# Transformer layer: retention, paged block attention, memory attention, gates, two feed-forwards

A Trainium2 kernel in raw Bass, and a series of changes to it. Each change is traced through the code, then its result is given.

The kernel runs one transformer layer over 256 prompt tokens and 8 decode samples, with each engine given its own instruction stream and ordered only by hand-placed semaphores. Weights arrive through `raw`; ACT and DVE split them into high and low parts in `splitH` and `splitL`, and PE multiplies them into two sets of four PSUM banks, which `set_free[c]` hands back. Retention states pass through two buffers `state[p]`: Pool loads them, ACT scales and stores them, DVE updates them and PE reads them. Decode attention streams cache pages through four slots of `K.kv`, with `kv_full[s]` and `kv_used[s]` counting loads and releases. Many tensors are placed at explicit SBUF offsets, so later phases wait on counts of earlier ones before they begin.

## The inputs

The reference program's inputs, by name, type and shape:

~~~text
x_prompt: float32 [1, 256, 2048]
x_sample: float32 [8, 1, 2048]
mem_prompt: float32 [1, 256, 2048]
cache_k: float32 [1, 80, 128, 8, 128]
cache_v: float32 [1, 80, 128, 8, 128]
cache_mem_k: float32 [1, 8, 256, 4, 256]
cache_mem_v: float32 [1, 8, 256, 4, 256]
state_ret: float32 [1, 8, 4, 256, 256]
page_table: int32 [8, 8]
t5_table: float32 [32, 8]
ffn1_norm: float32 [1, 2048]
ffn1_w1: float32 [1, 2048, 5632]
ffn1_w3: float32 [1, 2048, 5632]
ffn1_w2: float32 [1, 5632, 2048]
mix_norm: float32 [1, 2048]
mem_norm: float32 [1, 2048]
w_in: float32 [1, 2048, 8192]
w_mem_kv: float32 [1, 2048, 2048]
w_gate: float32 [1, 2048, 6144]
b_gate: float32 [1, 6144]
w_br_moba: float32 [1, 1024, 2048]
w_br_ret: float32 [1, 1024, 2048]
w_br_mem: float32 [1, 1024, 2048]
w_out: float32 [1, 2048, 2048]
ffn2_norm: float32 [1, 2048]
ffn2_w1: float32 [1, 2048, 5632]
ffn2_w3: float32 [1, 2048, 5632]
ffn2_w2: float32 [1, 5632, 2048]
final_norm: float32 [2048]
~~~

## The kernel

This version passes the check below. Parts that the changes do not touch are left out, as marked.

~~~python
import numpy as np
import concourse.bass as bass
import concourse.mybir as mybir
F32 = mybir.dt.float32
F32R = mybir.dt.float32r
I32 = mybir.dt.int32
ALU = mybir.AluOpType
ACT = mybir.ActivationFunctionType
AX = mybir.AxisListType
P = 128
D_MODEL, SEQ, DEC, PAST, PAGE = 2048, 256, 8, 1024, 128
A_HEADS, A_DH, MOBA_BLOCK, MOBA_TOPK, T5_BUCKETS, T5_MAX_DIST = 8, 128, 256, 3, 32, 128
R_HEADS, R_DK, R_DV, ROPE_BASE = 4, 256, 256, 10000.0
M_HEADS, M_DH, N_MEM = 4, 256, 256
BR_W = 1024
D_FF, EPS, NEG_INF = 5632, 1e-6, -1e30
N = SEQ + DEC
KT = D_MODEL // P
BT = BR_W // P
UK, UC = 8, 256
NPAGES = PAST // PAGE
N_BLOCKS = PAST // MOBA_BLOCK
HID = 16
FFN_BLOCKS = [(0, 16), (16, 16), (32, 12)]
B_MEM = 0
B_FFN1 = B_MEM + 2
FFN_BODIES = sum(n // 4 + 2 for _, n in FFN_BLOCKS)
B_IN = B_FFN1 + FFN_BODIES
B_IN_R, B_IN_A, B_IN_M = B_IN, B_IN + 4, B_IN + 7
B_GATE = B_IN + 8
B_OUT = B_GATE + 12
B_FFN2 = B_OUT + 2
B_END = B_FFN2 + FFN_BODIES
C_QA, C_QR, C_QM = 0, 3 * BR_W, 7 * BR_W
GAMMA = [1.0 - 2.0 ** (-5 - h) for h in range(R_HEADS)]
CONSTS = ["ident", "cos", "sin", "decay", "kdecay", "bucket_prompt", "bucket_decode"]
def t5_bucket(n):
    exact = T5_BUCKETS // 2
    nf = np.maximum(n, 1).astype(np.float32)
    large = exact + (np.log(nf / exact) / np.float32(np.log(T5_MAX_DIST / exact))
                     * (T5_BUCKETS - exact)).astype(np.int32)
    return np.where(n < exact, n, np.minimum(large, T5_BUCKETS - 1))
# ... lines 43 to 64 left out
def build(nc, d, o, sem, PS, block):
    base = -(-nc.sbuf_base // 64) * 64
    def at(name, shape, offset, dt=F32):
        return nc.alloc_sbuf_tensor_at(name, [P, *shape], dt, offset=base + offset)
    ROWT = N * 4
    A_X = 0
    A_H = A_X + KT * ROWT
    A_HID = A_H + 2 * KT * ROWT
    A_RAW = A_HID + 2 * HID * ROWT
    A_SPLIT = A_RAW + 4 * UK * UC * 4
    A_EV = A_SPLIT + 4 * UK * UC * 4
    A_SMALL = A_EV + 8 * ROWT
    A_MID = A_SMALL + 1856
# ... lines 78 to 85 left out
    EV = at("EV", [8, N], A_EV)
    off = A_SMALL
    def small(name, shape, dt=F32):
        nonlocal off
        t = at(name, shape, off, dt)
        off += -(-int(np.prod(shape)) * 4 // 32) * 32
        assert off <= A_MID
        return t
# ... lines 94 to 98 left out
    TAIL = A_MID + 48128
# ... lines 100 to 102 left out
    MX = small("MX", [2, 2, 2])
# ... lines 104 to 114 left out
    HB = A_HID + 2 * BT * ROWT
# ... lines 116 to 145 left out
    AD = A_MID + 16384
    kvA = at("kvA", [4, BR_W], A_MID)
    qBA = at("qBA", [2, BR_W], AD)
    SMALL_D = A_MID + 3 * T8 + 8192 + 12288
# ... lines 150 to 152 left out
    DEC_A = A_MID + 3 * T8
# ... lines 154 to 167 left out
    t5row = at("t5row", [2 * SEQ], A_EV + 5184)
    def dec_tiles(kind, where, pages, heads):
        w = DEC * pages * heads * 4
        t = {n: at(f"{kind}_{n}", [DEC, pages, heads], where + k * w) for k, n in enumerate(("S", "L"))}
# ... lines 172 to 182 left out
    DA = dec_tiles("A", DEC_A, NPAGES, A_HEADS)
    DM = dec_tiles("M", A_EV, 2, M_HEADS)
    scratch = {n: nc.dram_tensor(f"scratch_{n}", list(s), F32, kind="Internal").ap() for n, s in {
# ... lines 186 to 227 left out
    def turn(name, srcs, rows, width, dest):
        turns.append((name, srcs, rows, width, dest))
# ... lines 230 to 239 left out
    def turn_tokens(name, src, dest):
        for tt in range(2):
            for g in range(2):
                turn(name, [(src[:, 4 * g + k, tt * P:(tt + 1) * P], k) for k in range(4)], P, P,
                     dest[:, tt, g * 512:(g + 1) * 512].rearrange("p (a c) -> p a c", a=4))
    def turn_samples(name, src, dest):
        for g in range(2):
            turn(name, [(src[:, 4 * g + k, SEQ:N], k) for k in range(4)], DEC, P,
                 dest[g * 512:(g + 1) * 512])
# ... lines 249 to 253 left out
        def __init__(self, t, *ix):
            self.t, self.ix = t, ix
        def __getitem__(self, cols):
            return self.t[(slice(0, DEC), *self.ix, cols)].rearrange("p (a c) -> p a c", a=4)
# ... lines 258 to 274 left out
    def turns_of(name):
        return [(q, t) for q, t in enumerate(turns) if t[0] == name]
    def turns_until(name):
        return turns_of(name)[-1][0] + 1
    def pe_turns(pe, name):
        for q, (_, srcs, rows_out, width, _) in turns_of(name):
            if q >= 2:
                pe.wait_ge(turn_out, q - 1)
            for src, block in srcs:
                n = src.shape[0]
                last = nc.tensor.transpose(PS[0:rows_out, q % 2, block * width:(block + 1) * width],
                                           src, ident[0:n, 0:n])
            last.then_inc(turned, 1)
    def act_turns(act, name):
        for q, (_, srcs, rows_out, width, dest) in turns_of(name):
            act.wait_ge(turned, q + 1)
            nc.scalar.activation(dest, PS[0:rows_out, q % 2, 0:len(srcs) * width].rearrange(
                "p (a c) -> p a c", a=len(srcs)), ACT.Copy).then_inc(turn_out, 1)
    def wait_count(eng, s, n):
        if not (isinstance(n, int) and n <= 0):
            eng.wait_ge(s, n)
    def first_apart(eng, n, body):
        body(0)
        with eng.Fori(1, n) as i:
            body(i)
    def sp_unit(sp, B, c, u, src):
        if not (isinstance(B, int) and B == 0 and c == 0):
            sp.wait_ge(split_ready, 8 * B + 4 * c + u - 3)
        nk = src.shape[0] // P
        sp.dma_start(raw[:, u, 0:nk, :], src.rearrange("(k p) c -> p k c", p=P)).then_inc(raw_full[u], 16)
    def sp_wide(sp, B, W, col):
        for c in range(2):
            for u in range(4):
                sp_unit(sp, B, c, u, W[(u % 2) * UK * P:(u % 2 + 1) * UK * P,
                                       bass.ds(col + 512 * c + UC * (u // 2), UC)])
    def sp_ffn(sp, B0, w1, w3, w2):
        B = B0
        for t0, n in FFN_BLOCKS:
            with sp.Fori(0, n // 4) as i:
                for c in range(2):
                    for u in range(4):
                        W = w1 if u < 2 else w3
                        sp_unit(sp, i + B, c, u, W[(u % 2) * UK * P:(u % 2 + 1) * UK * P,
                                                   bass.ds(i * 512 + (t0 * P + UC * c), UC)])
            B += n // 4
            nk = n // 2
            with sp.Fori(0, 2) as i:
                for c in range(2):
                    for u in range(4):
# ... lines 324 to 327 left out
    def sp_gates(sp):
        with sp.Fori(0, 4) as i:
            for s in range(6):
                b, c, br = s // 2, s % 2, s % 3
                col = i * 512 + UC * (s // 3)
                for u in range(4):
# ... lines 334 to 338 left out
                    sp_unit(sp, i * 3 + (B_GATE + b), c, u, src)
    def act_split(act, B, c, u, nk=UK):
        act.wait_ge(raw_full[u], 32 * B + 16 * (c + 1))
        if not (isinstance(B, int) and B == 0 and c == 0 and u < 2):
            act.wait_ge(unit_used, 8 * B + 4 * c + u - 1)
        nc.scalar.activation(splitH[:, u % 2, 0:nk, :], raw[:, u, 0:nk, :], ACT.Copy).then_inc(hi_ready, 1)
    def dve_split(dve, B, c, u, nk=UK):
        dve.wait_ge(hi_ready, 8 * B + 4 * c + u + 1)
        nc.vector.tensor_tensor(splitL[:, u % 2, 0:nk, :], raw[:, u, 0:nk, :],
                                splitH[:, u % 2, 0:nk, :].bitcast(F32), ALU.subtract).then_inc(split_ready, 1)
    def split_body(split, eng, B, evac, nks=(8, 8, 8, 8), last=False):
        for c in range(2):
            split(eng, B, c, 2, nks[2])
            split(eng, B, c, 3, nks[3])
            if not (last and c == 1):
                nB, n_c = (B, 1) if c == 0 else (B + 1, 0)
                split(eng, nB, n_c, 0)
                split(eng, nB, n_c, 1)
            evac(B, c)
    def pe_unit(pe, B, c, u, rhs, tiles, n, start, stop):
        H, L = rhs
        pe.wait_ge(split_ready, 8 * B + 4 * c + u + 1)
        for m in range(2):
            out = PS[:, 4 * c + 2 * (u // 2) + m, 0:n]
            for j, k in enumerate(tiles):
                w_hi = splitH[:, u % 2, j, m * P:(m + 1) * P]
                w_lo = splitL[:, u % 2, j, m * P:(m + 1) * P]
                first, final = start and j == 0, stop and j == len(tiles) - 1
                nc.tensor.matmul(out, w_hi, H[:, k, 0:n], start=first, stop=False)
                nc.tensor.matmul(out, w_hi, L[:, k, 0:n], start=False, stop=False)
                last = nc.tensor.matmul(out, w_lo, H[:, k, 0:n], start=False, stop=final)
        last.then_inc(unit_used, 1)
    def pe_step_free(pe, B, c):
        wait_count(pe, set_free[c], B)
    def pe_drained(pe, B):
        pe.wait_ge(set_free[0], B)
        pe.wait_ge(set_free[1], B)
    def pe_wide(pe, B, rhs, n=N, nk=UK):
        for c in range(2):
            pe_step_free(pe, B, c)
            for u in range(4):
                pe_unit(pe, B, c, u, rhs, range((u % 2) * nk, (u % 2 + 1) * nk), n, u % 2 == 0, u % 2 == 1)
    def pe_ffn(pe, B0):
        B = B0
        for _, n in FFN_BLOCKS:
            pe_drained(pe, B)
            with pe.Fori(0, n // 4) as i:
                pe_wide(pe, i + B, (hH, hL))
            B += n // 4
            pe_drained(pe, B)
            with pe.Fori(0, 2) as i:
                pe_wide(pe, i + B, (hidH, hidL), nk=n // 2)
            B += 2
    def pe_gates(pe):
        with pe.Fori(0, 4) as i:
            for s in range(6):
                B, c = i * 3 + (B_GATE + s // 2), s % 2
                pe_step_free(pe, B, c)
                o_br = ((oaH, oaL), (orH, orL), (omH, omL))[s % 3]
                for u in range(4):
                    if u < 2:
                        pe_unit(pe, B, c, u, (hH, hL), range(u * UK, (u + 1) * UK), N, u == 0, u == 1)
                    else:
                        pe_unit(pe, B, c, u, o_br, range((u - 2) * 4, (u - 1) * 4), N, u == 2, u == 3)
    def step_made(eng, B, c):
        eng.wait_ge(unit_used, 8 * B + 4 * c + 4)
    def ffn_evac_act(act, up0, B0, i):
        def evac(B, c):
            step_made(act, B, c)
            nc.scalar.activation(EV[:, 2 * c:2 * c + 2, :], PS[:, 4 * c:4 * c + 2, 0:N],
                                 ACT.Silu).then_inc(silu_ready, 1)
        return evac
    def ffn_up_evac_dve(dve, up0, i):
        def evac(B, c):
# ... lines 413 to 421 left out
            nc.vector.tensor_tensor(hidL[:, bass.ds(i * 4 + 2 * c, 2), :], prod, hi.bitcast(F32),
                                    ALU.subtract).then_inc(set_free[c], 1)
        return evac
    def add_evac_dve(dve, i, scale):
        def evac(B, c):
            step_made(dve, B, c)
            x4 = xT[:, bass.ds(i * 8 + 4 * c, 4), :]
            nc.vector.scalar_tensor_tensor(x4, PS[:, 4 * c:4 * c + 4, 0:N], scale, x4,
                                           ALU.mult, ALU.add).then_inc(set_free[c], 1)
        return evac
    def none(B, c):
        pass
    FFN_UPS = 2 * sum(n // 4 for _, n in FFN_BLOCKS)
    def split_ffn(split, eng, B0, which, final):
        B, ups = B0, which * FFN_UPS
        on_act = split is act_split
# ... lines 438 to 449 left out
    NORMS = {"mem": 0, "ffn1": 1, "mix": 2, "ffn2": 3, "final": 4}
    def norm_args(name):
        return {"mem": (memT, N_MEM, G_MEM), "ffn1": (xT, N, G_FFN1), "mix": (xT, N, G_MIX),
                "ffn2": (xT, N, G_FFN2), "final": (xT, N, G_FINAL)}[name]
    def act_norm(act, name):
        src, n, _ = norm_args(name)
        q = NORMS[name]
        for r in range(4):
            if 4 * q + r >= 2:
                act.wait_ge(sq_used, 4 * q + r - 1)
            nc.scalar.activation(EV[:, 4 * (r % 2):4 * (r % 2) + 4, 0:n], src[:, 4 * r:4 * r + 4, 0:n],
                                 ACT.Square).then_inc(sq_ready, 1)
        act.wait_ge(ms_ready, q + 1)
        nc.scalar.activation(rt[:, 0:n], rs[:, 0:n], ACT.Sqrt).then_inc(sqrt_ready, 1)
    def pe_norm(pe, name):
        _, n, _ = norm_args(name)
        q = NORMS[name]
        for r in range(4):
            pe.wait_ge(sq_ready, 4 * q + r + 1)
            for k in range(4):
                last = nc.tensor.matmul(PS[:, 7, 0:n], ones[:, :], EV[:, 4 * (r % 2) + k, 0:n],
                                        start=r == 0 and k == 0, stop=r == 3 and k == 3)
            last.then_inc(sq_used, 1)
    def refine(link, y, m, t):
        link(nc.vector.tensor_tensor(t, y, y, ALU.mult))
        link(nc.vector.scalar_tensor_tensor(t, t, -0.5, m, ALU.mult, ALU.mult))
        link(nc.vector.scalar_tensor_tensor(y, t, 1.5, y, ALU.add, ALU.mult))
# ... lines 477 to 500 left out
        def att(h):
            if h >= 2:
                pe.wait_ge(att_sb, h - 1)
            for jt in range(2):
                for dt in range(2):
                    last = nc.tensor.matmul(PS[:, 2 + h % 2, jt * SEQ + jt * P:(jt + 1) * SEQ],
                                            krT[:, 2 * h + dt, jt * P:(jt + 1) * P],
                                            qrT[:, 2 * h + dt, jt * P:SEQ], start=dt == 0, stop=dt == 1)
            last.then_inc(att_ps, 1)
# ... lines 510 to 548 left out
    def dve_retention(dve, link):
        def att(h):
            dve.wait_ge(att_ps, h + 1)
            nc.vector.tensor_tensor(attb[:, h % 2, 0, :], PS[:, 2 + h % 2, 0:SEQ], decay[:, h, 0:SEQ], ALU.mult)
            nc.vector.tensor_tensor(attb[:, h % 2, 1, P:SEQ], PS[:, 2 + h % 2, SEQ + P:2 * SEQ],
                                    decay[:, h, SEQ:SEQ + P], ALU.mult).then_inc(att_sb, 1)
        att(0)
        for h in range(R_HEADS):
            for jt in range(2):
                kk = krTok[:, jt, h * R_DK:(h + 1) * R_DK]
                last = nc.vector.tensor_scalar(kk, kk, kdecay[:, h, jt:jt + 1], None, ALU.mult)
            last.then_inc(kd_ready, 1)
            if h + 1 < R_HEADS:
                if h >= 1:
                    dve.wait_ge(o_ps, h)
                att(h + 1)
            dve.wait_ge(ms_ps, h + 1)
            nc.vector.tensor_scalar(rs[:, 0:SEQ], PS[:, 5, 0:SEQ], 1.0 / R_DV, EPS, ALU.mult,
                                    ALU.add).then_inc(r_var, 1)
            dve.wait_ge(r_sqrt, h + 1)
            y = ry[:, 0:SEQ]
            link(nc.vector.reciprocal(y, rt[:, 0:SEQ]))
            refine(link, y, rs[:, 0:SEQ], rt[:, 0:SEQ])
            for et in range(2):
                t = sqb[:, h % 2, et, :]
                link(nc.vector.tensor_tensor(t, PS[:, 4, et * SEQ:(et + 1) * SEQ], y, ALU.mult))
                link(nc.vector.tensor_tensor(t, t, grT[:, 2 * h + et, 0:SEQ], ALU.mult))
                link(nc.vector.tensor_copy(orH[:, 2 * h + et, 0:SEQ], t))
                last = nc.vector.tensor_tensor(orL[:, 2 * h + et, 0:SEQ], t,
                                               orH[:, 2 * h + et, 0:SEQ].bitcast(F32), ALU.subtract)
            last.then_inc(r_done, 1)
    def pool_states(pool):
        def body(i):
            for p in range(2):
                b = i * 2 + p
                wait_count(pool, s_back[p], i * 16)
                wait_count(pool, s_read, i * 2)
                pool.dma_start(state[p][:, :, :, :], d["state_ret"][bass.ds(b, 1), :, :, :].rearrange(
                    "a h (t p) e -> p (a h) t e", p=P)).then_inc(s_in[p], 16)
                pool.dma_start(vB[:, p, :], scratch["vr"][bass.ds(b, 1), :].to_broadcast([P, BR_W])
                               ).then_inc(vb_in[p], 16)
        first_apart(pool, DEC // 2, body)
    def act_states(act):
        with act.Fori(0, DEC // 2) as i:
            for p in range(2):
                act.wait_ge(s_in[p], i * 16 + 16)
                for h in range(R_HEADS):
                    last = nc.scalar.activation(state[p][:, h, :, :], state[p][:, h, :, :], ACT.Copy,
                                                scale=GAMMA[h])
                last.then_inc(s_scaled, 1)
            for p in range(2):
                act.wait_ge(s_new, i * 2 + (p + 1))
                act.dma_start(o["ret_state_sample"][bass.ds(i * 2 + p, 1), :, :, :].rearrange(
                    "a h (t p) e -> p (a h) t e", p=P), state[p][:, :, :, :]).then_inc(s_back[p], 16)
    def dve_states(dve):
        with dve.Fori(0, DEC // 2) as i:
            for p in range(2):
                dve.wait_ge(s_scaled, i * 2 + (p + 1))
                dve.wait_ge(vb_in[p], i * 16 + 16)
                for h in range(R_HEADS):
                    for dt in range(2):
                        s = state[p][:, h, dt, :]
                        last = nc.vector.scalar_tensor_tensor(
                            s, vB[:, p, h * R_DV:(h + 1) * R_DV],
                            krT[:, 2 * h + dt, bass.ds(i * 2 + (SEQ + p), 1)], s, ALU.mult, ALU.add)
                last.then_inc(s_new, 1)
            for p in range(2):
                dve.wait_ge(s_read, i * 2 + (p + 1))
                nc.vector.tensor_copy(orS[:, :, bass.ds(i * 2 + p, 1)],
                                      PS[:, p, 0:BT].rearrange("p (a c) -> p a c", c=1)).then_inc(os_out, 1)
    def pe_states(pe):
        def body(i):
            for p in range(2):
                pe.wait_ge(s_new, i * 2 + (p + 1))
                wait_count(pe, os_out, i * 2)
                for h in range(R_HEADS):
                    for et in range(2):
                        for dt in range(2):
                            last = nc.tensor.matmul(
                                PS[:, p, 2 * h + et:2 * h + et + 1], state[p][:, h, dt, et * P:(et + 1) * P],
                                qrT[:, 2 * h + dt, bass.ds(i * 2 + (SEQ + p), 1)],
                                start=dt == 0, stop=dt == 1)
                last.then_inc(s_read, 1)
        first_apart(pe, DEC // 2, body)
    class Kind:
        def __init__(self, name, heads, dt, et, causal, qT, kT, vtok, oH, oL, scale, q0):
            self.name, self.heads, self.dt, self.et, self.causal = name, heads, dt, et, causal
            self.qT, self.kT, self.vtok, self.oH, self.oL, self.scale = qT, kT, vtok, oH, oL, scale
            self.q0 = q0
        def keys(self, it):
            return P * (it + 1) if self.causal else SEQ
    KA = Kind("A", A_HEADS, 1, 1, True, qaT, kaT, vaTok, oaH, oaL, A_DH ** -0.5, 0)
    KM = Kind("M", M_HEADS, 2, 2, False, qmT, mkT, mvTok, omH, omL, M_DH ** -0.5, A_HEADS)
    def pe_attend(pe, K):
        def scores(h):
            q = K.q0 + h
            if q >= 2:
                pe.wait_ge(a_p, q - 1)
            for it in range(2):
                for dt in range(K.dt):
                    last = nc.tensor.matmul(PS[:, q % 2, it * SEQ:it * SEQ + K.keys(it)],
                                            K.qT[:, K.dt * h + dt, it * P:(it + 1) * P],
                                            K.kT[:, K.dt * h + dt, 0:K.keys(it)],
                                            start=dt == 0, stop=dt == K.dt - 1)
            last.then_inc(a_s, 1)
        def rest(h):
# ... lines 655 to 666 left out
            for et in range(K.et):
                c0 = (h * K.et + et) * P
                for jt in range(2):
                    i0 = jt * P if K.causal else 0
                    last = nc.tensor.matmul(PS[:, 4 + q % 2, et * SEQ + i0:(et + 1) * SEQ],
                                            K.vtok[:, jt, c0:c0 + P], attb[:, q % 2, jt, i0:SEQ],
# ... lines 673 to 679 left out
    def dve_attend(dve, link, K):
        def soft(h):
            q = K.q0 + h
            dve.wait_ge(a_s, q + 1)
            if q >= 2:
                dve.wait_ge(a_pt, q - 1)
            if K.causal:
                dve.wait_ge(bias_in[h % 2], 32 * (h // 2 + 1))
            for it in range(2):
                n = K.keys(it)
                s, ps = sqb[:, q % 2, it, 0:n], PS[:, q % 2, it * SEQ:it * SEQ + n]
                if K.causal:
                    last = nc.vector.scalar_tensor_tensor(s, ps, K.scale, bias[:, h % 2, it, 0:n],
                                                          ALU.mult, ALU.add)
                else:
                    last = nc.vector.tensor_scalar(s, ps, K.scale, None, ALU.mult)
            last.then_inc(a_p, 1)
# ... lines 697 to 703 left out
        def norm(h):
            q = K.q0 + h
            dve.wait_ge(a_exp, q + 1)
            link(nc.vector.reciprocal(MX[:, q % 2, 1, :], MX[:, q % 2, 1, :]))
            for it in range(2):
                s = sqb[:, q % 2, it, 0:K.keys(it)]
                last = nc.vector.tensor_scalar(s, s, MX[:, q % 2, 1, it:it + 1], None, ALU.mult)
            last.then_inc(a_norm, 1)
        def lo(h):
            q = K.q0 + h
            dve.wait_ge(a_hi, q + 1)
            t = slice(K.et * h, K.et * (h + 1))
            nc.vector.tensor_tensor(K.oL[:, t, 0:SEQ], PS[:, 4 + q % 2, 0:K.et * SEQ].rearrange(
                "p (a c) -> p a c", a=K.et), K.oH[:, t, 0:SEQ].bitcast(F32), ALU.subtract).then_inc(a_lo, 1)
# ... lines 718 to 724 left out
        def exps(h):
            q = K.q0 + h
            act.wait_ge(a_max, q + 1)
            for it in range(2):
                s = sqb[:, q % 2, it, 0:K.keys(it)]
                last = nc.scalar.activation(s, s, ACT.Exp, bias=MX[:, q % 2, 0, it:it + 1],
                                            accum_out=MX[:, q % 2, 1, it:it + 1])
            last.then_inc(a_exp, 1)
# ... lines 733 to 744 left out
        def hi(h):
            q = K.q0 + h
            act.wait_ge(a_o, q + 1)
            nc.scalar.activation(K.oH[:, K.et * h:K.et * (h + 1), 0:SEQ], PS[:, 4 + q % 2, 0:K.et * SEQ].rearrange(
                "p (a c) -> p a c", a=K.et), ACT.Copy).then_inc(a_hi, 1)
# ... lines 750 to 755 left out
    class Decode:
        def __init__(self, name, pages, heads, kv, qB, t, qscr, base, scale, oT, oL):
            self.name, self.pages, self.heads, self.kv, self.qB, self.t = name, pages, heads, kv, qB, t
            self.qscr, self.base, self.scale, self.oH, self.oL = qscr, base, scale, oT, oL
            self.dh = BR_W // heads
            self.et = self.dh // P
            self.q = 0 if name == "A" else 1
    DKA = Decode("A", NPAGES, A_HEADS, kvA, qBA, DA, "qa", 0, A_DH ** -0.5, oaH, oaL)
    DKM = Decode("M", 2, M_HEADS, kvM, qBM, DM, "qm", 2 * DEC * NPAGES, M_DH ** -0.5, omH, omL)
    def pool_decode(pool, K, values):
        def body(i):
            for p in range(2):
                b = i * 2 + p
                if not values:
                    wait_count(pool, kq_ready, i * 2 * K.pages + K.q * DEC * NPAGES)
                    pool.dma_start(K.qB[:, p, :], scratch[K.qscr][bass.ds(b, 1), :].to_broadcast([P, BR_W])
                                   ).then_inc(qb_in[p], 16)
                for g in range(K.pages):
                    n = p * K.pages + g
                    at_n = K.base + values * DEC * K.pages + n
                    s = n % 4
                    wait_count(pool, kv_used[s], i * (2 * K.pages // 4) + at_n // 4)
                    if K.name == "A":
                        page = pool.value_load(ptab[0:1, bass.ds(i * 2 * K.pages + n, 1)],
                                               min_val=0, max_val=d["cache_k"].shape[0] - 1)
                        src = d["cache_v" if values else "cache_k"][bass.ds(page, 1), :, :].rearrange(
                            "a p c -> (a p) c")
                    else:
                        src = d["cache_mem_v" if values else "cache_mem_k"][
                            bass.ds(b, 1), g * P:(g + 1) * P, :].rearrange("a p c -> (a p) c")
                    pool.dma_start(K.kv[:, s, :], src).then_inc(kv_full[s], 16)
        first_apart(pool, DEC // 2, body)
    def dve_scores(dve, K):
        with dve.Fori(0, DEC // 2) as i:
            for p in range(2):
                dve.wait_ge(qb_in[p], i * 16 + 64 * K.q + 16)
                for g in range(K.pages):
                    n = p * K.pages + g
                    s = n % 4
                    dve.wait_ge(kv_full[s], i * (16 * (2 * K.pages // 4)) + 16 * ((K.base + n) // 4 + 1))
                    last = nc.vector.tensor_tensor(K.kv[:, s, :], K.kv[:, s, :], K.qB[:, p, :], ALU.mult)
                    last.then_inc(kq_ready, 1)
                    dve.wait_ge(kq_ready, i * 2 * K.pages + (K.q * DEC * NPAGES + n + 1))
                    nc.vector.tensor_reduce(
                        K.t["S"][:, bass.ds(i * 2 + p, 1), g, :].rearrange("p a h -> p (a h)"),
                        K.kv[:, s, :].rearrange("p (h c) -> p h c", h=K.heads), AX.X, ALU.add
                    ).then_inc(kv_used[s], 1)
    def dve_softmax(dve, link, K):
        t = K.t
        w = DEC * K.heads
        S, L = t["S"], t["L"]
        by = lambda x: x[:, :, :].unsqueeze(2).to_broadcast([P, DEC, K.pages, K.heads])
        if K.name == "A":
            dve.wait_ge(gate_ps, 1)
            g2 = PS[:, 0, 0:DEC * NPAGES * A_HEADS].rearrange("p (b n two h) -> p b n two h", b=DEC, two=2, h=A_HEADS)
            for n in range(N_BLOCKS):
                nc.vector.tensor_copy(t["gate"][:, :, n, :], g2[:, :, n, 0, :])
# ... lines 813 to 865 left out
    def act_softmax(act, K):
        act.wait_ge(d_logit, K.q + 1)
        last = nc.scalar.activation(K.t["L"][:, :, :, :], K.t["L"][:, :, :, :], ACT.Exp)
        if K.name == "A":
            last = nc.scalar.activation(K.t["eo"][:, :, :], K.t["om"][:, :, :], ACT.Exp)
        last.then_inc(d_exp, 1)
    def pool_softmax(pool, K):
        pool.wait_ge(d_max, K.q + 1)
        nc.gpsimd.partition_all_reduce(K.t["mx"][:, :, :].rearrange("p b h -> p (b h)"),
                                       K.t["mp"][:, :, :].rearrange("p b h -> p (b h)"), P,
                                       bass.bass_isa.ReduceOp.max).then_inc(d_maxall, 1)
    def pe_softmax(pe, K):
        w = DEC * K.heads
        if K.name == "A":
            for s in range(4):
                pe.wait_ge(kv_used[s], (K.base + DEC * K.pages) // 4)
            nc.tensor.matmul(PS[:, 1, 0:w], ones[:, :], own[:, :, :].rearrange("p h b -> p (h b)"),
                             start=True, stop=True)
            nc.tensor.matmul(PS[:, 0, 0:DEC * K.pages * K.heads], ones[:, :],
                             K.t["S"][:, :, :, :].rearrange("p b g h -> p (b g h)"), start=True, stop=True
                             ).then_inc(gate_ps, 1)
        pe.wait_ge(d_sb, K.q + 1)
        nc.tensor.matmul(PS[:, 3, 0:w], ones[:, :], K.t["se"][:, :, :].rearrange("p b h -> p (b h)"),
                         start=True, stop=True).then_inc(sum_ps, 1)
    def pe_values(pe, K):
        pe.wait_ge(d_prob, K.q + 1)
        def body(i):
            for p in range(2):
                wait_count(pe, d_os, i * 2 + 8 * K.q)
                for g in range(K.pages):
                    n = p * K.pages + g
                    s = n % 4
                    pe.wait_ge(kv_full[s], i * (16 * (2 * K.pages // 4)) + 16 * (
                        (K.base + DEC * K.pages + n) // 4 + 1))
                    for t in range(BT):
                        last = nc.tensor.matmul(
                            PS[:, 4 + p, t:t + 1], K.kv[:, s, t * P:(t + 1) * P],
                            K.t["L"][:, bass.ds(i * 2 + p, 1), g, t // K.et:t // K.et + 1].rearrange("p a h -> p (a h)"),
                            start=g == 0 and t == 0, stop=g == K.pages - 1, skip_group_check=True)
                    last.then_inc(kv_used[s], 1)
        first_apart(pe, DEC // 2, body)
    def dve_values(dve, K):
        s = (2 * K.pages - 1) % 4
        with dve.Fori(0, DEC // 2) as i:
            for p in range(2):
                n = K.base + DEC * K.pages + (p + 1) * K.pages - 1
                dve.wait_ge(kv_used[n % 4], i * (2 * K.pages // 4) + (n // 4 + 1))
                nc.vector.tensor_copy(K.t["oS"][:, :, bass.ds(i * 2 + p, 1)],
                                      PS[:, 4 + p, 0:BT].rearrange("p (a c) -> p a c", c=1)).then_inc(d_os, 1)
    def dve_decode_out(dve, link, K):
        t = K.t
        dve.wait_ge(d_os, 8 * K.q + 8)
        o_s = t["oS"][:, :, :]
        if K.name == "A":
            link(nc.vector.tensor_tensor(t["eo"][:, :, :], t["eo"][:, :, :], t["x1"][:, :, :], ALU.mult))
            link(nc.vector.tensor_tensor(t["o2"][:, :, :], vaS[:, :, :], t["eo"][:, :, :].rearrange("p b h -> p h b"),
                                         ALU.mult))
            link(nc.vector.tensor_tensor(o_s, o_s, t["o2"][:, :, :], ALU.add))
        link(nc.vector.tensor_copy(K.oH[:, :, SEQ:N], o_s))
        link(nc.vector.tensor_tensor(K.oL[:, :, SEQ:N], o_s, K.oH[:, :, SEQ:N].bitcast(F32), ALU.subtract))
    def copy_evac(eng, dst, sc=True):
        def evac(B, c):
            step_made(eng, B, c)
            d4 = dst[:, 4 * c:4 * c + 4, :]
            n = d4.shape[-1]
            nc.scalar.activation(d4, PS[:, 4 * c:4 * c + 4, 0:n], ACT.Copy).then_inc(set_free[c], 1)
        return evac
    def silu_evac(eng, dst):
        def evac(B, c):
            step_made(eng, B, c)
            nc.scalar.activation(dst[:, 4 * c:4 * c + 4, :], PS[:, 4 * c:4 * c + 4, 0:N],
                                 ACT.Silu).then_inc(set_free[c], 1)
        return evac
    def rotate_evac(dve, link, dst, scale):
        def evac(B, c):
# ... lines 941 to 943 left out
            for h in range(2):
# ... lines 945 to 953 left out
                if h == 0:
                    link(last)
            last.then_inc(set_free[c], 1)
        return evac
    def gate_evac_act(act, i, s):
        def evac(B, c):
            step_made(act, B, c)
            for m in range(2):
                g = bass.ds(i * 4 + (G_BIAS + KT * (s % 3) + 2 * (s // 3) + m), 1)
                last = nc.scalar.activation(EV[:, 2 * c + m, :], PS[:, 4 * c + m, 0:N], ACT.Sigmoid,
                                            bias=gT[:, g])
            last.then_inc(sig_ready, 1)
        return evac
    def gate_evac_dve(dve, i, s):
        MS = 4
        def evac(B, c):
            br, p = s % 3, s // 3
            dve.wait_ge(sig_ready, i * 6 + (s + 1))
            if br == 0:
                wait_count(dve, merge_step, i * 2 * MS + MS * p)
                nc.vector.tensor_tensor(EV[:, 4:6, :], EV[:, 2 * c:2 * c + 2, :],
                                        PS[:, 4 * c + 2:4 * c + 4, 0:N], ALU.mult).then_inc(set_free[c], 1)
                return
            n = lambda k: i * 2 * MS + (MS * p + k)
            if br == 2:
                dve.wait_ge(merge_step, n(1))
            nc.vector.tensor_tensor(EV[:, 6:8, :], EV[:, 2 * c:2 * c + 2, :],
                                    PS[:, 4 * c + 2:4 * c + 4, 0:N], ALU.mult).then_inc(set_free[c], 1)
            dve.wait_ge(set_free[c], B + 1)
            if br == 1:
                dve.wait_ge(set_free[1 - c], B + c)
            nc.vector.tensor_tensor(EV[:, 4:6, :], EV[:, 4:6, :], EV[:, 6:8, :], ALU.add).then_inc(merge_step, 1)
            if br == 2:
                hi = mgH[:, bass.ds(i * 4 + 2 * p, 2), :]
                dve.wait_ge(merge_step, n(2))
                nc.vector.tensor_copy(hi, EV[:, 4:6, :]).then_inc(merge_step, 1)
                dve.wait_ge(merge_step, n(3))
                nc.vector.tensor_tensor(mgL[:, bass.ds(i * 4 + 2 * p, 2), :], EV[:, 4:6, :],
                                        hi.bitcast(F32), ALU.subtract).then_inc(merge_step, 1)
        return evac
    def split_gates(split, eng):
        def body(i):
            for s in range(6):
                B, c = i * 3 + (B_GATE + s // 2), s % 2
                split(eng, B, c, 2, 4)
                split(eng, B, c, 3, 4)
                nB, n_c = (B, 1) if c == 0 else (B + 1, 0)
                split(eng, nB, n_c, 0)
                split(eng, nB, n_c, 1)
                (gate_evac_act if split is act_split else gate_evac_dve)(eng, i, s)(B, c)
        if split is act_split:
            with eng.Fori(0, 4) as i:
                body(i)
        else:
            first_apart(eng, 4, body)
    class Link:
        def __init__(self, eng, s):
            self.eng, self.s, self.n = eng, s, 0
        def __call__(self, inst):
            self.n += 1
            inst.then_inc(self.s, 1)
            self.eng.wait_ge(self.s, self.n)
            return inst
    @block.sync
    def _(sp):
# ... lines 1019 to 1027 left out
        sp_ffn(sp, B_FFN1, d["ffn1_w1"], d["ffn1_w3"], d["ffn1_w2"])
        with sp.Fori(0, 4) as i:
            sp_wide(sp, i + B_IN_R, d["w_in"], i * BR_W + C_QR)
        with sp.Fori(0, 3) as i:
# ... lines 1032 to 1044 left out
    def _(pool):
# ... lines 1046 to 1057 left out
        pool.dma_start(sinT[:, :], d["sin"]).then_inc(rot_in, 16)
        pool.dma_start(kdecay[:, :, :], d["kdecay"]).then_inc(decay_in, 16)
        pool.dma_start(decay[:, :, :], d["decay"]).then_inc(decay_in, 16)
        pool.wait_ge(turn_out, turns_until("r"))
        pool.dma_start(scratch["vr"], vrS[0:DEC, :]).then_inc(kept, 16)
# ... lines 1063 to 1070 left out
        pool_states(pool)
        pool.wait_ge(s_back[0], 64)
        pool.wait_ge(s_back[1], 64)
        pool.wait_ge(r_all_done, 1)
        pool.dma_start(t5w[0:T5_BUCKETS, :], d["t5_table"]).then_inc(t5_in, 16)
# ... lines 1076 to 1087 left out
        for h in range(A_HEADS):
            if h >= 2:
                pool.wait_ge(a_p, h - 1)
            for it in range(2):
                diag = bass.AP(tensor=scratch["t5"].tensor, offset=h * P * 2 * SEQ + SEQ - 1 - it * P,
                               ap=[[2 * SEQ - 1, P], [1, SEQ]])
                pool.dma_start(bias[:, h % 2, it, :], diag).then_inc(bias_in[h % 2], 16)
        pool.wait_ge(kept, 80)
        pool.wait_ge(stored, 96)
# ... lines 1097 to 1111 left out
    def _(pe):
# ... lines 1113 to 1178 left out
        pe_drained(pe, B_OUT)
        pe.wait_ge(merge_step, 4 * KT // 2)
        with pe.Fori(0, 2) as i:
            pe_wide(pe, i + B_OUT, (mgH, mgL))
# ... lines 1183 to 1191 left out
    def _(act):
# ... lines 1193 to 1203 left out
        split_ffn(act_split, act, B_FFN1, 0, False)
        act.wait_ge(set_free[0], B_IN)
        act.wait_ge(set_free[1], B_IN)
        act_norm(act, "mix")
        act.wait_ge(stored, 32)
# ... lines 1209 to 1222 left out
        split_body(act_split, act, B_IN_A + 2, copy_evac(act, vaT))
        act.wait_ge(s_back[0], 64)
        act.wait_ge(s_back[1], 64)
        act.wait_ge(kept, 64)
        act_turns(act, "a")
# ... lines 1228 to 1235 left out
        with act.Fori(0, 2) as i:
            split_body(act_split, act, i + B_OUT, none)
        act.wait_ge(set_free[0], B_FFN2)
        act.wait_ge(set_free[1], B_FFN2)
        act_norm(act, "ffn2")
        split_ffn(act_split, act, B_FFN2, 1, True)
        act.wait_ge(set_free[0], B_END)
        act.wait_ge(set_free[1], B_END)
        act_norm(act, "final")
        act_turns(act, "y")
    @block.vector
    def _(dve):
# ... lines 1248 to 1255 left out
        split_ffn(dve_split, dve, B_FFN1, 0, False)
        dve.wait_ge(set_free[0], B_IN)
        dve.wait_ge(set_free[1], B_IN)
        dve_norm(dve, link, "mix")
        dve.wait_ge(rot_in, 32)
# ... lines 1261 to 1265 left out
        split_body(dve_split, dve, B_IN_R + 3, none)
        dve.wait_ge(decay_in, 32)
        dve.wait_ge(turn_out, turns_until("r"))
        dve_retention(dve, link)
        dve_states(dve)
        dve.wait_ge(os_out, DEC)
        dve.wait_ge(s_back[0], 64)
        dve.wait_ge(s_back[1], 64)
        w = R_HEADS * DEC
        nc.vector.tensor_tensor(orS2[:, :, :], orS[:, :, :], orS[:, :, :], ALU.mult).then_inc(samp_sq, 1)
        dve.wait_ge(samp_ms, 1)
        nc.vector.tensor_scalar(rs[:, 0:w], PS[:, 5, 0:w], 1.0 / R_DV, EPS, ALU.mult, ALU.add).then_inc(samp_var, 1)
        dve.wait_ge(samp_sqrt, 1)
        link(nc.vector.reciprocal(ry[:, 0:w], rt[:, 0:w]))
# ... lines 1280 to 1285 left out
        link(nc.vector.tensor_copy(orH[:, :, SEQ:N], orS2[:, :, :]))
        nc.vector.tensor_tensor(orL[:, :, SEQ:N], orS2[:, :, :], orH[:, :, SEQ:N].bitcast(F32),
                                ALU.subtract).then_inc(r_all_done, 1)
        for k in range(3):
            split_body(dve_split, dve, B_IN_A + k, none)
        dve.wait_ge(t5_ps, 1)
        nc.vector.memset(t5row[0:A_HEADS, SEQ:2 * SEQ], NEG_INF)
        nc.vector.tensor_copy(biasD[:, :, :].rearrange("p g h -> p (g h)"), PS[:, 2, 0:64])
        nc.vector.tensor_copy(bias0[:, :], PS[:, 2, 64:64 + A_HEADS])
        link(nc.vector.tensor_copy(t5row[0:A_HEADS, 0:SEQ], PS[0:A_HEADS, 3, 0:SEQ]))
        nc.vector.tensor_copy(vaS[:, :, :], vaT[:, :, SEQ:N]).then_inc(t5_ready, 1)
        nc.vector.tensor_tensor(own[:, :, :], qaT[:, :, SEQ:N], kaT[:, :, SEQ:N], ALU.mult).then_inc(own_ready, 1)
        dve.wait_ge(own_ready, 1)
# ... lines 1299 to 1304 left out
        for s in range(4):
            dve.wait_ge(kv_used[s], DEC * NPAGES // 4)
        dve_softmax(dve, link, DKA)
        dve_values(dve, DKA)
# ... lines 1309 to 1313 left out
        for s in range(4):
            dve.wait_ge(kv_used[s], (DKM.base + DEC * 2) // 4)
        dve_softmax(dve, link, DKM)
        dve_values(dve, DKM)
# ... lines 1318 to 1320 left out
        with dve.Fori(0, 2) as i:
            split_body(dve_split, dve, i + B_OUT, add_evac_dve(dve, i, 1.0))
        dve.wait_ge(set_free[0], B_FFN2)
        dve.wait_ge(set_free[1], B_FFN2)
        dve_norm(dve, link, "ffn2")
        split_ffn(dve_split, dve, B_FFN2, 1, True)
        dve.wait_ge(set_free[0], B_END)
        dve.wait_ge(set_free[1], B_END)
        dve_norm(dve, link, "final", yT)
_INS = {
# ... lines 1331 to 1341 left out
_OUTS = {
# ... lines 1343 to 1350 left out
def kernel(**inputs):
# ... lines 1352 to 1357 left out
    d = {n: nc.dram_tensor(n, a.shape, mybir.dt.from_np(a.dtype), kind="ExternalInput").ap()
         for n, a in arrays.items()}
    o = {n: nc.dram_tensor(f"out_{n}", s, F32, kind="ExternalOutput").ap() for n, (s, _) in _OUTS.items()}
    with ExitStack() as ctx:
        PS = ctx.enter_context(nc.psum_tensor("PS", [P, 8, 512], F32))
        build(nc, d, o, lambda name: ctx.enter_context(nc.semaphore(name)), PS,
# ... lines 1364 to 1367 left out
~~~

## The check

Each version is built for the chip and then run in the instruction-level simulator with its race detector on. The run must end, and the outputs must be finite and agree with the reference within bounds. A version can fail by a data race (a PSUM bank conflict among them), a semaphore race, a deadlock, NaN or inf, wrong values, a read of memory that it has not written, or a refusal by the build. The simulator fills memory that was never written with NaN and refuses most reads of bytes that still belong to an earlier tile.

## Change 1, to the kernel above

~~~diff
--- before.py
+++ after.py
@@ -578,16 +578,20 @@
                                                orH[:, 2 * h + et, 0:SEQ].bitcast(F32), ALU.subtract)
             last.then_inc(r_done, 1)
     def pool_states(pool):
-        def body(i):
+        with pool.Fori(0, DEC // 2) as i:
             for p in range(2):
                 b = i * 2 + p
-                wait_count(pool, s_back[p], i * 16)
-                wait_count(pool, s_read, i * 2)
+                pool.wait_ge(s_back[p], i * 16)
+                pool.wait_ge(s_read, i * 2)
                 pool.dma_start(state[p][:, :, :, :], d["state_ret"][bass.ds(b, 1), :, :, :].rearrange(
                     "a h (t p) e -> p (a h) t e", p=P)).then_inc(s_in[p], 16)
                 pool.dma_start(vB[:, p, :], scratch["vr"][bass.ds(b, 1), :].to_broadcast([P, BR_W])
                                ).then_inc(vb_in[p], 16)
-        first_apart(pool, DEC // 2, body)
+            for p in range(2):
+                b = i * 2 + p
+                pool.wait_ge(s_new, i * 2 + (p + 1))
+                pool.dma_start(o["ret_state_sample"][bass.ds(b, 1), :, :, :].rearrange(
+                    "a h (t p) e -> p (a h) t e", p=P), state[p][:, :, :, :]).then_inc(s_back[p], 16)
     def act_states(act):
         with act.Fori(0, DEC // 2) as i:
             for p in range(2):
~~~

The change runs `pool_states` as one loop from zero with plain waits, and adds a store of `state[p]` from the pool queue that also increments `s_back[p]`. Two things are to be checked: whether a wait on `s_back[p]` at `i * 16` covers every earlier store reading `state[p]` before its reload, and whether `s_new` at `i * 2 + (p + 1)` orders the pool's store after the DVE update.

`act_states` already stores `state[p]` once per pass with `.then_inc(s_back[p], 16)`, and the new pool store adds another 16. Each pass now adds 32, while the reload still waits for `i * 16`. At `i` = 1 that is 16, which one store alone, or engine counts from both, can supply. The reload may then overwrite `state[p]` while the other store reads it.

`dve_states` adds one to `s_new` for each `p`, so `i * 2 + (p + 1)` does put the pool's store after the DVE update. ACT waits for the same value before its own store, and both address row `i * 2 + p` of `o["ret_state_sample"]`.

At `i` = 0, `p` = 0 both pass at `s_new` = 1, and neither waits for the other's 16 on `s_back[0]`. The Trainium skill's page "DMA: Bandwidth & Descriptors" gives only the completion semaphore as an order between DMAs. Two writes of one output row are therefore unordered, one pass before the faulty reload. Their bytes are equal at that point, but the reload fault would harm a chip.

Verdict: it fails with a data race.

Result: the version failed with a data race.

~~~text
RaceCondition: Single-core race (core 0)
WRITE(out_ret_state_sample) without proper synchronization with prior op WRITE(out_ret_state_sample) that updates s_back0 to 16, but this WRITE only waited on s_back0 >= 0. Both are SDMA packets (numbered per (queue, engine) ring, over the whole run, in the order their producers registered them): prior is packets on SWDGE queue 0 (qPoolDynamic) engines 0,1,2,3,4,5,6,7,8,9,10,11,12,13,14,15 (#18 on engine 0); current is packets on HWDGE queue of Activation (qActDynamicHW) engines 0,1,2,3,4,5,6,7,8,9,10,11,12,13,14,15 (#0 on engine 0): different DMA queues, and nothing but a waited semaphore ord [cut]
[cut]
~~~

## Change 2, to the kernel above

This one passes the check and is taken as given; a later change starts from it.

~~~diff
--- before.py
+++ after.py
@@ -767,14 +767,14 @@
             for p in range(2):
                 b = i * 2 + p
                 if not values:
-                    wait_count(pool, kq_ready, i * 2 * K.pages + K.q * DEC * NPAGES)
+                    pool.wait_ge(kq_ready, i * 2 * K.pages + K.q * DEC * NPAGES)
                     pool.dma_start(K.qB[:, p, :], scratch[K.qscr][bass.ds(b, 1), :].to_broadcast([P, BR_W])
                                    ).then_inc(qb_in[p], 16)
                 for g in range(K.pages):
                     n = p * K.pages + g
                     at_n = K.base + values * DEC * K.pages + n
                     s = n % 4
-                    wait_count(pool, kv_used[s], i * (2 * K.pages // 4) + at_n // 4)
+                    pool.wait_ge(kv_used[s], i * (2 * K.pages // 4) + at_n // 4)
                     if K.name == "A":
                         page = pool.value_load(ptab[0:1, bass.ds(i * 2 * K.pages + n, 1)],
                                                min_val=0, max_val=d["cache_k"].shape[0] - 1)
~~~

## Change 3, on top of change 2

~~~diff
--- before.py
+++ after.py
@@ -290,13 +290,6 @@
             act.wait_ge(turned, q + 1)
             nc.scalar.activation(dest, PS[0:rows_out, q % 2, 0:len(srcs) * width].rearrange(
                 "p (a c) -> p a c", a=len(srcs)), ACT.Copy).then_inc(turn_out, 1)
-    def wait_count(eng, s, n):
-        if not (isinstance(n, int) and n <= 0):
-            eng.wait_ge(s, n)
-    def first_apart(eng, n, body):
-        body(0)
-        with eng.Fori(1, n) as i:
-            body(i)
     def sp_unit(sp, B, c, u, src):
         if not (isinstance(B, int) and B == 0 and c == 0):
             sp.wait_ge(split_ready, 8 * B + 4 * c + u - 3)
@@ -369,7 +362,7 @@
                 last = nc.tensor.matmul(out, w_lo, H[:, k, 0:n], start=False, stop=final)
         last.then_inc(unit_used, 1)
     def pe_step_free(pe, B, c):
-        wait_count(pe, set_free[c], B)
+        pe.wait_ge(set_free[c], B)
     def pe_drained(pe, B):
         pe.wait_ge(set_free[0], B)
         pe.wait_ge(set_free[1], B)
@@ -578,16 +571,15 @@
                                                orH[:, 2 * h + et, 0:SEQ].bitcast(F32), ALU.subtract)
             last.then_inc(r_done, 1)
     def pool_states(pool):
-        def body(i):
+        with pool.Fori(0, DEC // 2) as i:
             for p in range(2):
                 b = i * 2 + p
-                wait_count(pool, s_back[p], i * 16)
-                wait_count(pool, s_read, i * 2)
+                pool.wait_ge(s_back[p], i * 16)
+                pool.wait_ge(s_read, i * 2)
                 pool.dma_start(state[p][:, :, :, :], d["state_ret"][bass.ds(b, 1), :, :, :].rearrange(
                     "a h (t p) e -> p (a h) t e", p=P)).then_inc(s_in[p], 16)
                 pool.dma_start(vB[:, p, :], scratch["vr"][bass.ds(b, 1), :].to_broadcast([P, BR_W])
                                ).then_inc(vb_in[p], 16)
-        first_apart(pool, DEC // 2, body)
     def act_states(act):
         with act.Fori(0, DEC // 2) as i:
             for p in range(2):
@@ -617,10 +609,10 @@
                 nc.vector.tensor_copy(orS[:, :, bass.ds(i * 2 + p, 1)],
                                       PS[:, p, 0:BT].rearrange("p (a c) -> p a c", c=1)).then_inc(os_out, 1)
     def pe_states(pe):
-        def body(i):
+        with pe.Fori(0, DEC // 2) as i:
             for p in range(2):
                 pe.wait_ge(s_new, i * 2 + (p + 1))
-                wait_count(pe, os_out, i * 2)
+                pe.wait_ge(os_out, i * 2)
                 for h in range(R_HEADS):
                     for et in range(2):
                         for dt in range(2):
@@ -629,7 +621,6 @@
                                 qrT[:, 2 * h + dt, bass.ds(i * 2 + (SEQ + p), 1)],
                                 start=dt == 0, stop=dt == 1)
                 last.then_inc(s_read, 1)
-        first_apart(pe, DEC // 2, body)
     class Kind:
         def __init__(self, name, heads, dt, et, causal, qT, kT, vtok, oH, oL, scale, q0):
             self.name, self.heads, self.dt, self.et, self.causal = name, heads, dt, et, causal
@@ -684,7 +675,7 @@
             if q >= 2:
                 dve.wait_ge(a_pt, q - 1)
             if K.causal:
-                dve.wait_ge(bias_in[h % 2], 32 * (h // 2 + 1))
+                dve.wait_ge(bias_in[h % 2], 16 * (h // 2 + 1))
             for it in range(2):
                 n = K.keys(it)
                 s, ps = sqb[:, q % 2, it, 0:n], PS[:, q % 2, it * SEQ:it * SEQ + n]
@@ -763,7 +754,7 @@
     DKA = Decode("A", NPAGES, A_HEADS, kvA, qBA, DA, "qa", 0, A_DH ** -0.5, oaH, oaL)
     DKM = Decode("M", 2, M_HEADS, kvM, qBM, DM, "qm", 2 * DEC * NPAGES, M_DH ** -0.5, omH, omL)
     def pool_decode(pool, K, values):
-        def body(i):
+        with pool.Fori(0, DEC // 2) as i:
             for p in range(2):
                 b = i * 2 + p
                 if not values:
@@ -784,7 +775,6 @@
                         src = d["cache_mem_v" if values else "cache_mem_k"][
                             bass.ds(b, 1), g * P:(g + 1) * P, :].rearrange("a p c -> (a p) c")
                     pool.dma_start(K.kv[:, s, :], src).then_inc(kv_full[s], 16)
-        first_apart(pool, DEC // 2, body)
     def dve_scores(dve, K):
         with dve.Fori(0, DEC // 2) as i:
             for p in range(2):
@@ -889,9 +879,9 @@
                          start=True, stop=True).then_inc(sum_ps, 1)
     def pe_values(pe, K):
         pe.wait_ge(d_prob, K.q + 1)
-        def body(i):
+        with pe.Fori(0, DEC // 2) as i:
             for p in range(2):
-                wait_count(pe, d_os, i * 2 + 8 * K.q)
+                pe.wait_ge(d_os, i * 2 + 8 * K.q)
                 for g in range(K.pages):
                     n = p * K.pages + g
                     s = n % 4
@@ -903,7 +893,6 @@
                             K.t["L"][:, bass.ds(i * 2 + p, 1), g, t // K.et:t // K.et + 1].rearrange("p a h -> p (a h)"),
                             start=g == 0 and t == 0, stop=g == K.pages - 1, skip_group_check=True)
                     last.then_inc(kv_used[s], 1)
-        first_apart(pe, DEC // 2, body)
     def dve_values(dve, K):
         s = (2 * K.pages - 1) % 4
         with dve.Fori(0, DEC // 2) as i:
@@ -970,7 +959,7 @@
             br, p = s % 3, s // 3
             dve.wait_ge(sig_ready, i * 6 + (s + 1))
             if br == 0:
-                wait_count(dve, merge_step, i * 2 * MS + MS * p)
+                dve.wait_ge(merge_step, i * 2 * MS + MS * p)
                 nc.vector.tensor_tensor(EV[:, 4:6, :], EV[:, 2 * c:2 * c + 2, :],
                                         PS[:, 4 * c + 2:4 * c + 4, 0:N], ALU.mult).then_inc(set_free[c], 1)
                 return
@@ -992,7 +981,7 @@
                                         hi.bitcast(F32), ALU.subtract).then_inc(merge_step, 1)
         return evac
     def split_gates(split, eng):
-        def body(i):
+        with eng.Fori(0, 4) as i:
             for s in range(6):
                 B, c = i * 3 + (B_GATE + s // 2), s % 2
                 split(eng, B, c, 2, 4)
@@ -1001,11 +990,6 @@
                 split(eng, nB, n_c, 0)
                 split(eng, nB, n_c, 1)
                 (gate_evac_act if split is act_split else gate_evac_dve)(eng, i, s)(B, c)
-        if split is act_split:
-            with eng.Fori(0, 4) as i:
-                body(i)
-        else:
-            first_apart(eng, 4, body)
     class Link:
         def __init__(self, eng, s):
             self.eng, self.s, self.n = eng, s, 0
~~~

The change removes `wait_count` and `first_apart`, turns their users into plain loops and waits, and lowers the `bias_in` threshold in `dve_attend` from 32 to 16 per head pair. Two things are to be checked: whether every wait in the merged loops can be met at `i` equal to zero, and whether `bias_in[h % 2]` at `16 * (h // 2 + 1)` means both `bias` transfers of head `h` have landed.

At `i` = 0 the merged loops ask for zero of `s_back[p]`, `s_read`, `os_out`, of `d_os` for kind A, and of `merge_step` at `s` = 0; `pe_step_free` asks for zero when `B` is 0. A count of zero meets each. Kind M asks `d_os` for 8, the eight copies of `dve_values` for kind A. At `s` = 3 `merge_step` must be 4, and the DVE's own steps 1 and 2 add one and three. The loops keep four trips, so these waits can all be met.

For each head the pool starts two transfers, `it` = 0 and 1, and each has `.then_inc(bias_in[h % 2], 16)`, so one head adds 32. Head 0 now waits for 16, while its loop reads both `bias[:, 0, 0, 0:128]` and `bias[:, 0, 1, 0:256]`.

No wait stands between the two transfers. The Trainium skill's page "DMA: Bandwidth & Descriptors" says engines post their increments independently, so 16 on `bias_in[0]` may come from either transfer or from both in part. The DVE can add unlanded `bias`. Head 2 also fails, since its 32 is already supplied by head 0, but head 0 is reached first.

Verdict: it fails with a semaphore race.

Result: the version failed with a semaphore race.

~~~text
SemaphoreRace: DVE (I-15449) waits for semaphore $175 bias_in0 >= 16, which can be met by Pool (I-1484) (incremented it to 16) and also by Pool (I-1485) (incremented it to 32): on hardware the wait may pass after either.
~~~

## Change 4, to the kernel above

~~~diff
--- before.py
+++ after.py
@@ -617,10 +617,10 @@
                 nc.vector.tensor_copy(orS[:, :, bass.ds(i * 2 + p, 1)],
                                       PS[:, p, 0:BT].rearrange("p (a c) -> p a c", c=1)).then_inc(os_out, 1)
     def pe_states(pe):
-        def body(i):
+        with pe.Fori(0, DEC // 2) as i:
             for p in range(2):
                 pe.wait_ge(s_new, i * 2 + (p + 1))
-                wait_count(pe, os_out, i * 2)
+                pe.wait_ge(os_out, i * 2)
                 for h in range(R_HEADS):
                     for et in range(2):
                         for dt in range(2):
@@ -629,7 +629,6 @@
                                 qrT[:, 2 * h + dt, bass.ds(i * 2 + (SEQ + p), 1)],
                                 start=dt == 0, stop=dt == 1)
                 last.then_inc(s_read, 1)
-        first_apart(pe, DEC // 2, body)
     class Kind:
         def __init__(self, name, heads, dt, et, causal, qT, kT, vtok, oH, oL, scale, q0):
             self.name, self.heads, self.dt, self.et, self.causal = name, heads, dt, et, causal
~~~

The change folds the separate first iteration of `pe_states` into one loop from zero and makes its `os_out` wait unconditional. Two things are to be checked: whether the wait on `os_out` at `i * 2` passes in the first iteration without any earlier increment, and whether in later iterations it keeps the matmuls from overwriting `PS[:, p, 0:BT]` before `dve_states` has copied it.

In the folded loop `i` runs 0 to 3, the same four passes as `body(0)` followed by `Fori(1, n)`. At `i` = 0 the wait asks `os_out` for 0, and a count is never below zero, so it holds without any increment. The other wait asks `s_new` for 1 and 2, which `dve_states` supplies from its two updates before it waits on `s_read`. PE then raises `s_read` to 1 and 2, which releases the two copies. No engine waits here on something that needs its own later step. The columns read from `qrT` are `SEQ + p`, as in the separate pass.

`dve_states` adds one to `os_out` after each copy of `PS[:, p, 0:BT]`, two per pass. At pass `i` the threshold `i * 2` therefore counts every copy of the earlier passes, for both `p`, before the eight columns `2 * h + et` of bank `p` are rewritten.

Within a pass each copy waits for `s_read` at `i * 2 + (p + 1)`, set by the last matmul of that bank. While PE works on `p` = 1 the DVE may copy `p` = 0, and those are different banks. Each bank is rewritten only after it has been read.

Verdict: it passes the check.

Result: the version passed the check.
